# A change to a kernel

A Trainium2 kernel in raw Bass. Each change is traced through the code before it is run; then its result is given, and at the end why.

## The inputs

From the reference program:

~~~python
D_MODEL = 1024
BATCH = 1
SEQ = 256
DEPTH = 1
HEAD_DIM = 64
A_Q_HEADS = 8
A_KV_HEADS = 2
A_WINDOW = 128
B_GROUPS = ((128, 1), (512, 4), (2048, 16))
B_HEADS_PER_GROUP = 8
A_WIDTH = A_Q_HEADS * HEAD_DIM
B_WIDTH = B_HEADS_PER_GROUP * HEAD_DIM
N_BRANCHES = 2
N_BUCKETS = 32
MAX_DISTANCE = 1024
REL_HEADS = A_Q_HEADS + len(B_GROUPS) * B_HEADS_PER_GROUP
PROJ_SIZES = (A_WIDTH, A_KV_HEADS * HEAD_DIM, A_KV_HEADS * HEAD_DIM,
              len(B_GROUPS) * B_WIDTH, len(B_GROUPS) * B_WIDTH, len(B_GROUPS) * B_WIDTH,
              A_WIDTH, B_WIDTH, N_BRANCHES * D_MODEL)
IN_WIDTH = sum(PROJ_SIZES)
EPS = 1e-6
NEG_INF = -1e30
DEPTH_2 = 2
BRANCH_W = D_MODEL // 2
N_BRANCH = 3
NSA_HEADS = 8
NSA_GROUPS = 2
NSA_HPG = NSA_HEADS // NSA_GROUPS
NSA_DH = BRANCH_W // NSA_HEADS
NSA_KV = NSA_GROUPS * NSA_DH
CMP_BLOCK = 32
CMP_STRIDE = 16
CMP_HIDDEN = 2 * NSA_DH
SEL_BLOCK = 64
SEL_TOPK = 8
WINDOW = 512
Q_BLOCK = 128
RET_HEADS = 4
RET_DK = RET_DV // 2
def setup_inputs(seed=0):
    out = dict(first_inputs(seed))
    for name, value in second_inputs(seed + 1).items():
        if name != "x":
            out[name + "_2"] = value
    return out
def setup_inputs(seed=0):
    import zlib
    import numpy as np
    out = dict(_drawn_inputs(seed))
    spreads = {}
    factors = {'norm_gain': 8.0,
     'q_norm_a': 8.0,
     'k_norm_a': 8.0,
     'q_norm_b': 8.0,
     'k_norm_b': 8.0,
     'sink_a': 8.0,
     'b_merge': 8.0,
     'cmp_pe_k_2': 29.328,
     'ret_gn_2': 23.12,
     'conv_b_2': 162.706,
     'conv_ln_b_2': 51.696,
     'rel_table_2': 8.0,
     'norm_mix_2': 8.0,
     'cmp_w1_k_2': 8.0,
     'cmp_w2_k_2': 8.0,
     'cmp_pe_v_2': 8.0,
     'cmp_w1_v_2': 8.0,
     'cmp_w2_v_2': 8.0,
     'conv_w_2': 5.464,
     'conv_ln_g_2': 50.353,
     'norm_mlp_2': 8.0}
    for name, (base, spread) in spreads.items():
        noise = np.random.default_rng([zlib.crc32(name.encode()), seed]).standard_normal(out[name].shape)
        drawn = base * np.exp(spread * noise) if base else spread * noise
        out[name] = jnp.asarray(drawn.astype(out[name].dtype))
    for name, factor in factors.items():
        out[name] = (out[name] * factor).astype(out[name].dtype)
    return out
~~~

## The kernel

This version passes the check below. Parts that the changes do not touch are left out, as marked.

~~~python
from contextlib import ExitStack
import itertools
import numpy as np
import concourse.bass as bass
from concourse import mybir
F32 = mybir.dt.float32
F32R = mybir.dt.float32r
ALU = mybir.AluOpType
ACT = mybir.ActivationFunctionType
AX = mybir.AxisListType
P = 128
TOKENS, D = 256, 1024
NB = TOKENS // P
KC = D // P
HD = 64
H = 8
HALF = 4 * 512
PAIRS = [0, 4, 1, 5, 2, 6, 3, 7]
SLOTS = 6
HI_SLOTS = 3
EPS = 1e-6
MASKED = -1e30
LAYERS = 2
GROUPS = ((128, 1), (512, 4), (2048, 16))
N_CMP, CMP_STRIDE, CMP_LEN = 15, 16, 32
# ... lines 26 to 28 left out
TOEP = 3 * P
RUN = 2 * P
A_ROW, B_ROW = 2 * 3 * RUN, 2 * 5 * RUN
ROW = A_ROW + B_ROW + 512
# ... lines 33 to 64 left out
LAYER_HALVES = halves_of(LAYER_PANELS, ())
N_HALVES = len(LAYER_HALVES)
BY_TRANSFER = [f"{p}/1" for p in LAYER_WIDE[2:]]
BY_COLUMNS = ("cb", "ca", "k4", "q", *[f"ff{i}" for i in range(FF_PANELS)])
def transposed(name):
    return [f"{name}{b}" for b in range(NB)]
def by_columns(name):
    return [f"{name}{b}{i}" for i in range(2) for b in range(NB)]
# ... lines 73 to 142 left out
            elif e not in ("V", "O", "E", "N", "X", "h", "cmpN", "ro0", "ro1"):
                out.append(e)
    return out
BIAS_AT = {("qa", KC - 1): 0, **{("kava", k): k + 1 for k in range(KC)}}
FIRST_TILES = (by_columns("x") + [f"bias{i}" for i in range(9)]
# ... lines 148 to 154 stand in the diff
def used_before(name, halves):
    i = [h for h, _ in halves].index(name)
# ... lines 157 to 162 stand in the diff
        self.at, count = {}, list(self.before)
        start = sum(self.before)
        for i, n in enumerate(names):
            b = (start + i) % buffers
            self.at[n] = (b, count[b])
            count[b] += 1
        self.after = count
        self.each = [c - b for c, b in zip(count, self.before)]
class Part:
    def __init__(self, tiles, panels, halves, high, names, l):
        self.turns = dict(tile=tiles, panel=panels, half=halves, high=high)
        self.halves = names
        self.l = l
    def turn(self, kind, name):
        t = self.turns[kind]
        b, before = t.at[name]
        return b, before if self.l is None else self.l * t.each[b] + before
TILES_1 = Turns(FIRST_TILES, TILES)
PANELS_1 = Turns(FIRST_PANELS, 2)
HALVES_1 = Turns([h for h, _ in FIRST_HALVES], SLOTS)
TILES_2 = Turns(LAYER_TILES, TILES, TILES_1.after)
PANELS_2 = Turns(LAYER_PANELS, 2, PANELS_1.after)
HALVES_2 = Turns([h for h, _ in LAYER_HALVES], SLOTS, HALVES_1.after)
HIGH_1 = Turns([h for h, _ in FIRST_HALVES], HI_SLOTS)
HIGH_2 = Turns([h for h, _ in LAYER_HALVES], HI_SLOTS, HIGH_1.after)
# ... lines 188 to 193 left out
def area_map(sizes):
    at, end = {}, 0
    for name, size in sizes:
        at[name] = (end, end + size)
# ... lines 198 to 211 left out
def within(name, skip, size):
    at = AREA_2[name][0] + skip
# ... lines 214 to 225 left out
LOW_OF_BRANCH = (AREA_2["yc"], AREA_2["brT_lo"], within("L", 0, 1024))
# ... lines 227 to 232 left out
def block_kernel(nc, a, out):
    ctx = ExitStack()
    with ctx:
        def sb(name, *shape):
            return ctx.enter_context(nc.sbuf_tensor(name, [P, *shape], F32))
        def sem(name):
            return ctx.enter_context(nc.semaphore(name))
# ... lines 240 to 247 left out
        tok = sb("tok", NB, D)
# ... lines 249 to 259 left out
        panel = [ctx.enter_context(nc.psum_tensor(f"panel{i}", [P, 2, 512], F32)) for i in range(2)]
        heads_out = ctx.enter_context(nc.psum_tensor("heads_out", [P, 2, TOKENS], F32))
# ... lines 262 to 264 left out
        def head_bias(kind, head, odd):
            at, n = (0, 3) if kind == "A" else (A_ROW, 5)
            return bass.AP(tensor=bias_rows.tensor, offset=head * ROW + at + odd * (n * RUN + 1),
                           ap=[[2, P // 2], [RUN, n], [1, P]])
        def backwards(start, n, step=1, end=TOEP):
            first = end - 1 - start
            last = first - (n - 1) * step
# ... lines 272 to 280 left out
        def parts(name, at, n):
            s = name[0] + at
# ... lines 283 to 286 left out
        def st(s, *shape):
            n = int(np.prod(shape))
            v = stat[:, s:s + n]
            if len(shape) == 2:
                v = v.rearrange("p (a b) -> p a b", a=shape[0])
            return v
        ss, rstd = st(0, 2), st(2, 2)
        hs, hr = st(4, 2, 8), st(20, 2, 8)
        mxs = [st(36, 2, 3), st(224, 2, 3)]
# ... lines 296 to 298 left out
        cmx, cden, coef_c = st(122, 2, 8), st(138, 2, 8), st(154, 2, 8)
        half_power = stat[:, 170:178]
        bns, bna = sb("bns", 8, 6), sb("bna", 8, 2)
        brs = st(178, 2, 4)
        cns, cna, crs = sb("cns", 2, 6), sb("cna", 2, 2), st(186, 2)
        coef = stat[:, 190:222].rearrange("p (b u) -> p b u", b=2)
        zero = stat[:, 222:223]
# ... lines 306 to 311 stand in the diff
        loaded = sem("identity_and_first_gains_loaded")
        table_loaded = sem("bias_tables_loaded")
        onehot_loaded = sem("bucket_rows_loaded")
        table_parts = sem("bias_table_parts_ready")
        rope_loaded = sem("rotation_loaded")
# ... lines 317 to 341 left out
        squares = sem("row_squares_ready")
# ... lines 343 to 390 left out
        ret_ready = sem("retention_output_ready")
        branch_ready = sem("conv_branch_ready")
        cross_kept = sem("cross_products_kept")
        squares_high = sem("high_part_of_squares_ready")
        squares_full = sem("squares_of_relu_whole")
# ... lines 396 to 402 stand in the diff
        stored = sem("output_stored")
        taken = sem("operands_taken")
        block = ctx.enter_context(nc.Block())
        part_1 = Part(TILES_1, PANELS_1, HALVES_1, HIGH_1, FIRST_HALVES, None)
        def layer(l):
# ... lines 408 to 412 left out
        def wait_done(eng, sems, part, kind, name):
            b, before = part.turn(kind, name)
            eng.wait_ge(sems[b], before + 1)
            return b
        def wait_used(eng, part, name):
            p = dict(part.halves)[name]
            if p.startswith("cmpH"):
                wait_done(eng, tile_done, part, "tile", p)
            elif last_half(name, p, part.halves):
                wait_done(eng, panel_done, part, "panel", p)
            else:
                n = used_before(name, part.halves)
# ... lines 425 to 439 left out
        def round_half(act, part, n):
            if past_end(part, n):
                return
            name, slot, before, hi = places(part, n)
            if n >= HI_SLOTS:
                wait_used(act, part, part.halves[n - HI_SLOTS][0])
            act.wait_ge(half_loaded[slot], before * 16 + 16)
            w = width_of(name)
            if part.l is None and n == 0:
                act.activation(ring_lo[:, SLOTS + hi, 0:w // 2], ring[:, slot, 0:w // 2], ACT.Copy).then_inc(first_high, 1)
                act.activation(ring_lo[:, SLOTS + hi, w // 2:w], ring[:, slot, w // 2:w], ACT.Copy).then_inc(high_ready, 1)
                return
            act.activation(ring_lo[:, SLOTS + hi, 0:w], ring[:, slot, 0:w], ACT.Copy).then_inc(high_ready, 1)
            if by_transfer(part, n):
                act.activation(ring_lo[:, slot, 0:w], ring[:, slot, 0:w], ACT.Copy, scale=-1.0).then_inc(negated, 1)
# ... lines 455 to 458 left out
        def lows_by_vector(part, n):
            if part.l is None:
                return min(n + 1, len(FIRST_HALVES)) + sum(h not in BY_TRANSFER for h, _ in LAYER_HALVES[:max(0, n + 1 - len(FIRST_HALVES))])
            done = sum(h not in BY_TRANSFER for h, _ in LAYER_HALVES[:n + 1]) + sum(h not in BY_TRANSFER for h, _ in LAYER_HALVES[:max(0, n + 1 - N_HALVES)])
# ... lines 463 to 468 left out
        def low_half(g, part, n):
            if past_end(part, n):
                return
            name, slot, _, hi = places(part, n)
# ... lines 473 to 484 left out
            g.tensor_tensor(ring_lo[:, slot, 0:w], ring[:, slot, 0:w], ring_lo[:, SLOTS + hi, 0:w], ALU.subtract).then_inc(low_ready, 1)
# ... lines 486 to 501 left out
        def panel_of(eng, part, name):
            return panel[wait_done(eng, panel_done, part, "panel", name)]
# ... lines 504 to 518 left out
        def normalise_first(g, p):
# ... lines 520 to 522 left out
            if p < 4:
                g.tensor_tensor(den[:, :, us], den[:, :, us], sinks[:, :, us], ALU.add).then_inc(pool_step, 1)
                g.wait_ge(pool_step, next(pool_steps))
            g.tensor_tensor(c, den[:, :, us], minus_one.unsqueeze(2).broadcast_to([P, NB, 2]), ALU.pow).then_inc(pool_step, 1)
# ... lines 527 to 537 left out
        def normalise_layer(g, l, p):
# ... lines 539 to 542 left out
            g.tensor_tensor(c, den[:, :, us], minus_one.unsqueeze(2).broadcast_to([P, NB, 2]), ALU.pow).then_inc(pool_step, 1)
# ... lines 544 to 552 left out
        def _(sp):
            sorted_x = a["x"].rearrange("(i b s) d -> b i s d", b=NB, s=2)
            sp.dma_start(x[:, 0, :], sorted_x[0]).then_inc(x_loaded[0], 16)
            sp.dma_start(x[:, 1, :], sorted_x[1]).then_inc(x_loaded[1], 16)
            def load_half(part, name, source):
                i = [h for h, _ in part.halves].index(name)
                slot = part.turn("half", name)[0]
                if i >= SLOTS:
                    wait_used(sp, part, part.halves[i - SLOTS][0])
                w = width_of(name)
                sp.dma_start(ring[:, slot, 0:w], source[:, 0:w]).then_inc(half_loaded[slot], 16)
# ... lines 564 to 571 left out
            for copy in range(2):
                tabs = one("tabs")[BUCKETS * copy:BUCKETS * (copy + 1), :]
                sp.dma_start(tabs[:, 0:32], a["rel_bias"]).then_inc(table_loaded, 16)
                sp.dma_start(tabs[:, 32:40], a["rel_table"]).then_inc(table_loaded, 16)
            for i in range(3, SLOTS):
                load_first(i)
            sp.dma_start(rope[:, :, :, :], a["rope"]).then_inc(rope_loaded, 16)
            sp.dma_start(par[:, :], a["par"][0]).then_inc(par_loaded, 16)
            for i in range(SLOTS, 20):
                load_first(i)
            sp.wait_ge(rows_stored, 16 * 3)
            Es = one("E").rearrange("p (s j) -> p s j", s=2)
            def load_bias(n):
                if n >= 2:
                    sp.wait_ge(E_used, n - 1)
# ... lines 587 to 591 left out
                else:
                    for odd in range(2):
                        sp.dma_start(Es[odd:P:2, n % 2, 0:5 * P], head_bias("B", n - 4, odd)).then_inc(E_loaded[n % 2], 16)
# ... lines 595 to 614 left out
            sp.wait_ge(y_low, 4)
            sp.dma_start(x[:, :, :], a["x"].rearrange("(b p) d -> p b d", p=P)).then_inc(x_again, 16)
            sp.wait_ge(group_done, 2 * 4)
            sp.dma_start(two("En").rearrange("p (h j) -> p h j", h=H), toeplitz()).then_inc(En_loaded, 16)
            sp.dma_start(two("gain"), a["gains"][0].partition_broadcast(P)).then_inc(gain_loaded, 16)
            wait_done(sp, panel_done, part_1, "panel", "br01")
            sp.dma_start(decay[:, :, :], a["decay"]).then_inc(decay_loaded, 16)
            for i in range(SLOTS):
                name = LAYER_HALVES[i][0]
                slot = HALVES_2.at[name][0]
                wait_used(sp, part_1, FIRST_HALVES[len(FIRST_HALVES) - SLOTS + i][0])
                sp.dma_start(ring[:, slot, :], a["w_layers"][i]).then_inc(half_loaded[slot], 16)
            for l in range(LAYERS):
                part = layer(l)
                for i, (name, p) in enumerate(LAYER_HALVES):
                    if i >= SLOTS:
                        load_half(part, name, a["w_layers"][l * N_HALVES + i])
                    if name == "down0/6":
                        sp.wait_ge(squared, l * 8 + 8)
                        sp.dma_start(two("gain"), a["gains"][l + 1].partition_broadcast(P)).then_inc(gain_loaded, 16)
                if l == LAYERS - 1:
                    continue
                b, before = part.turn("panel", "ff71")
                sp.wait_ge(panel_done[b], before + 1)
                sp.dma_start(par[:, :], a["par"][l + 1]).then_inc(par_loaded, 16)
                for i in range(SLOTS):
                    name = LAYER_HALVES[i][0]
                    slot = HALVES_2.at[name][0]
# ... lines 643 to 652 stand in the diff
                sp.wait_ge(half_loaded[s], 16 * (HALVES_2.after[s] + (LAYERS - 1) * HALVES_2.each[s]))
        @block.tensor
        def _(pe):
            def tile_for(part, name):
                b, before = part.turn("tile", name)
                if part.l is not None or before:
                    pe.wait_ge(tile_evicted[b], before)
                return tile[b], tile_done[b]
            def panel_for(part, name):
                b, before = part.turn("panel", name)
# ... lines 663 to 665 left out
            def wait_evicted(part, name):
                b, before = part.turn("tile", name)
                pe.wait_ge(tile_evicted[b], before + 1)
            def tile_after(part, name, names):
                for n in names:
                    if part.turn("tile", n)[0] != part.turn("tile", name)[0]:
                        wait_evicted(part, n)
                return tile_for(part, name)
# ... lines 674 to 682 left out
            def parts_of(part, name):
                return ring_lo[:, SLOTS + part.turn("high", name)[0], :], ring_lo[:, part.turn("half", name)[0], :]
            def both_parts(part, name):
                wait_parts(part, name)
                low, high = part.turn("half", name)[0], SLOTS + part.turn("high", name)[0]
                return ring_lo[:, low:high + 1:high - low, :]
            def rows_out(part, name, of, halves, width=512, plan=None, step=None, ready=None, after={}, by_block=False):
                ps, done = panel_for(part, name)
                for i, half in enumerate(halves):
                    if ready:
                        ready(i)
# ... lines 694 to 697 left out
                    hi, lo = (w[:, 0:4 * width].rearrange("p (k n) -> p k n", k=4) for w in parts_of(part, half))
                    if half != "qa/0" and not (by_block and i == len(halves) - 1):
                        def high_weights(k, b):
                            for t in of:
                                pe.matmul(ps[:, b, 0:width], t[:, 4 * i + k, b * P:(b + 1) * P], hi[:, k, :], start=(i == k == 0 and t is of[0]),
                                          stop=False)
                        def low_weights(k, b):
                            return pe.matmul(ps[:, b, 0:width], of[0][:, 4 * i + k, b * P:(b + 1) * P], lo[:, k, :], start=False,
                                             stop=(i == len(halves) - 1 and k == 3))
                        for quarter in range(4):
                            if quarter < 2:
                                for n in range(3):
                                    high_weights((3 * quarter + n) // 2, (3 * quarter + n) % 2)
                            elif quarter == 2:
                                for b in range(NB):
                                    high_weights(3, b)
# ... lines 714 to 716 left out
                            else:
                                for k in range(1, 4):
                                    for b in range(NB):
                                        mm = low_weights(k, b)
                                mm.then_inc(done if i == len(halves) - 1 else half_used, 1)
                            if plan:
                                for e in plan[name, 4 * i + quarter]:
                                    step(*e)
                            if 4 * i + quarter in after:
                                after[4 * i + quarter]()
# ... lines 727 to 739 stand in the diff
                        if half == "qa/0" and k == 2:
                            pe.wait_ge(low_ready, 1)
                        for b in range(NB):
                            high, low = (t[:, 4 * i + k, b * P:(b + 1) * P] for t in of)
                            pe.matmul(ps[:, b, 0:width], high, hi[:, k, :], start=first, stop=False)
                            pe.matmul(ps[:, b, 0:width], high, lo[:, k, :], start=False, stop=False)
                            mm = pe.matmul(ps[:, b, 0:width], low, hi[:, k, :], start=False, stop=last)
                        if last:
                            mm.then_inc(done, 1)
                        elif k == 3:
                            mm.then_inc(half_used, 1)
# ... lines 751 to 755 left out
            def columns_out(part, name):
                ps, done = panel_for(part, name)
                for i in range(2):
                    hi, lo = (w.rearrange("p (k n) -> p k n", k=KC) for w in wait_parts(part, f"{name}/{i}"))
                    for m in range(2):
                        cols, to = slice(m * P, (m + 1) * P), ps[:, i, m * TOKENS:(m + 1) * TOKENS]
                        for k in range(KC):
                            pe.matmul(to, hi[:, k, cols], hT_hi[:, k, :], start=(k == 0), stop=False)
                            pe.matmul(to, hi[:, k, cols], hT_lo[:, k, :], start=False, stop=False)
                            mm = pe.matmul(to, lo[:, k, cols], hT_hi[:, k, :], start=False, stop=(k == KC - 1))
                    mm.then_inc(half_used if i == 0 else done, 1)
            def wide_columns_out(part, i, groups=1, before_last=None, after={}):
                n = KC // groups
                for group in range(groups):
                    if group:
                        before_last()
                    for j in range(2):
                        name = f"ff{i}{j}"
                        if group == 0:
                            ps, done = panel_for(part, name)
                        else:
                            b, _ = part.turn("panel", name)
                            ps, done = panel[b], panel_done[b]
                        hi, lo = (w.rearrange("p (k n) -> p k n", k=KC) for w in wait_parts(part, f"ff{i}/{j}"))
                        for m in range(2):
# ... lines 781 to 785 left out
                            for k in chunks:
                                mm = pe.matmul(ps[:, m, 0:TOKENS], lo[:, k, cols], hT_hi[:, k, :], start=False, stop=(k == KC - 1),
                                               skip_group_check=True)
                            if group == 0 and 2 * j + m in after:
                                after[2 * j + m]()
                        if group == groups - 1:
                            mm.then_inc(done, 1)
            def turn(part, name, source, n=4, rows=P):
                ps, done = tile_for(part, name)
                for i in range(n):
                    mm = pe.transpose(ps[0:rows, i * P:(i + 1) * P], source(i), ident[:, :])
                mm.then_inc(done, 1)
            def turn_columns(part, name, rows, i, ready, base):
                pe.wait_ge(ready, base + (i + 1))
# ... lines 800 to 829 left out
            def head_bias_row(i):
# ... lines 831 to 834 left out
                ps, done = tile_for(part, f"bias{i}")
                pe.matmul(ps[0:H, :], tabs[:, t * H:(t + 1) * H], onehot[:, i, :], start=True, stop=True).then_inc(done, 1)
# ... lines 837 to 842 left out
            for n, p in enumerate(FIRST_PANELS[:10]):
# ... lines 844 to 846 left out
                rows_out(part, p, of_h, two_halves(p), 256 if p == "kava" else 512,
                         ready=(lambda i: columns_ready(part, "x", i)) if p == "qa" else None, after=between)
# ... lines 849 to 915 left out
            def outputs_first(p):
# ... lines 917 to 928 left out
                PT = one("PT").rearrange("p (s g b k t) -> p s g b k t", s=2, g=2, b=2, k=2)
# ... lines 930 to 954 left out
            for l in range(LAYERS):
# ... lines 956 to 972 left out
                PR = two("PR").rearrange("p (h n) -> p h n", h=RET_H)
# ... lines 974 to 1040 left out
                def outputs_layer(p):
# ... lines 1042 to 1048 left out
                    PT = two("PT").rearrange("p (s j) -> p s j", s=2)
# ... lines 1050 to 1142 left out
        def _(act):
# ... lines 1144 to 1233 left out
            def step_first(e, u, g=0):
# ... lines 1235 to 1243 left out
                elif e == "T":
                    kind, h, n = units[u]
                    PT = one("PT").rearrange("p (s g j) -> p s g j", s=2, g=2)[:, u % 2]
# ... lines 1247 to 1322 left out
            for l in range(LAYERS):
# ... lines 1324 to 1345 left out
                def exp_layer(u):
# ... lines 1347 to 1349 left out
                    act.activation(L[:, P:3 * P], L[:, P:3 * P], ACT.Exp, bias=negmax[:, 1, u:u + 1],
                                   accum_out=den[:, 1, u:u + 1]).then_inc(probs, 1)
                def step_layer(e, u, g=0):
# ... lines 1353 to 1365 left out
                    elif e == "T":
                        kind, h, _ = units[u]
                        PT = two("PT").rearrange("p (s j) -> p s j", s=2)[:, u % 2]
# ... lines 1369 to 1378 left out
                    elif e == "cmpFv":
                        act.wait_ge(hid_in, l + 1)
                        act.activation(two("ht"), two("hy"), ACT.Tanh, scale=GELU_C).then_inc(hid_tanh, 1)
# ... lines 1382 to 1404 left out
                    elif e == "cz":
                        for b in range(NB):
                            ps = tile_of(act, part, f"cz{b}")
                            for c in range(4):
                                i = act.activation(z[:, c, b * P:(b + 1) * P], ps[:, c * P:(c + 1) * P], ACT.Identity,
                                                   scale=lnh[:, 0, c:c + 1], bias=lnh[:, 1, c:c + 1])
# ... lines 1411 to 1413 left out
                def wide_out(p):
                    if p != "qkr":
                        ps = panel_of(act, part, p)
                        for b in range(NB):
                            if p == "vr":
                                act.activation(two("vr").rearrange("p (b n) -> p b n", b=2)[:, b, :], ps[:, b, :], ACT.Identity,
                                               scale=rstd[:, b:b + 1]).then_inc(panel_sem(part, p), 1)
# ... lines 1421 to 1477 left out
                round_after(act, part, *[f"down0/{i}" for i in range(FF_PANELS)], "down1/0", "down1/1")
                if l < LAYERS - 1:
                    for b in range(NB):
                        evict_next(part, 0, b)
                round_after(act, part, *[f"down1/{i}" for i in range(2, FF_PANELS - 1)])
                if l < LAYERS - 1:
                    finish_next(part)
                round_after(act, part, f"down1/{FF_PANELS - 1}")
            unused = two("sq")[:, 0:512]
            act.wait_ge(x_updated, X_UPDATES - 1)
            for b in range(NB):
# ... lines 1489 to 1500 stand in the diff
            v.memset(one("tabs")[2 * BUCKETS:2 * BUCKETS + 1, :], 1.0).then_inc(pad_ready, 1)
            v.memset(zero, 0.0).then_inc(pad_ready, 1)
            v.memset(low, -3.0e38).then_inc(pad_ready, 1)
            v.memset(half_power, -0.5).then_inc(pad_ready, 1)
# ... lines 1505 to 1509 left out
            v.tensor_tensor(fold[0:4 * N_CMP, :], ident[0:4 * N_CMP, 0:2 * N_CMP], ident[0:4 * N_CMP, 2 * N_CMP:4 * N_CMP], ALU.add)
            def bias_table_parts():
                whole, split = one("tabs"), parts(AREA_1["tabs_parts"], 0, 40)
                first_copy, second_copy, mask = slice(0, BUCKETS), slice(BUCKETS, 2 * BUCKETS), slice(2 * BUCKETS, 2 * BUCKETS + 1)
# ... lines 1514 to 1536 left out
            def outputs_low_first(i):
                v.wait_ge(y_high, i + 1)
                hi, lo = (t[:, 2 * (i % 2):2 * (i % 2) + 2, :] for t in first_branch_parts(i // 2))
                v.tensor_tensor(lo, outputs_of_first(i).rearrange("p (c t) -> p c t", c=2), hi, ALU.subtract).then_inc(y_low, 1)
# ... lines 1541 to 1553 left out
            def low_tile(part, name, i, b, scale):
                ps = tile_of(v, part, f"{name}{b}{i}")
                ks, bs = slice(4 * i, 4 * i + 4), slice(b * P, (b + 1) * P)
                if part.l is None:
                    lo, of, hi = sorted_columns(hT_lo, i, b), ps[:, :].rearrange("p (c i s) -> p c i s", c=4, s=2), sorted_columns(hT_hi, i, b)
                else:
                    lo, of, hi = hT_lo[:, ks, bs], ps[:, :].rearrange("p (c t) -> p c t", c=4), hT_hi[:, ks, bs]
                v.scalar_tensor_tensor(lo, of, scale, hi, ALU.mult, ALU.subtract).then_inc(tile_sem(part, f"{name}{b}{i}"), 1)
# ... lines 1562 to 1591 left out
            def logits_group(u, g):
# ... lines 1593 to 1602 left out
                for b in range(NB):
                    init = first[:, 12 + h:13 + h] if kind == "A" else low
                    if g == 0:
                        at = backwards(P * (1 - b), TOKENS, end=TOEP * (1 + (u % 2 if kind == "A" else 0)))
                    else:
                        at = backwards(0, TOKENS, end=5 * P)
# ... lines 1609 to 1631 left out
            def first_panel_out(n, p):
                if n < len(NORMED):
                    nh = 2 if p == "kava" else 8
                    for b in range(NB):
# ... lines 1636 to 1638 left out
                        v.tensor_reduce(hs[:, b, 0:nh], squares_of[:, b, 0:nh * HD].rearrange("p (h d) -> p h d", d=HD),
                                        AX.X, ALU.add).then_inc(head_sum, 1)
# ... lines 1641 to 1659 left out
                elif p in ("ga", "gb"):
# ... lines 1661 to 1663 left out
                    to = one("sga" if p == "ga" else "sgb").rearrange("p (b n) -> p b n", b=2)
# ... lines 1665 to 1702 left out
            def merge(part, branches, mgt, base, last_branch=None):
                for i in range(branches):
                    for c in range(2):
                        ps = panel_of(v, part, f"br{i}{c}")
                        cs = slice(c * 512, (c + 1) * 512)
# ... lines 1708 to 1726 left out
            def add_columns(part, name, c, scale=None, split=False, ready=None):
                ps = panel_of(v, part, name)
                cs = slice(c * 512, (c + 1) * 512)
                for b in range(NB):
                    if scale is None:
                        v.tensor_tensor(x[:, b, cs], x[:, b, cs], ps[:, b, :], ALU.add).then_inc(panel_sem(part, name), 1)
                    else:
                        v.scalar_tensor_tensor(x[:, b, cs], ps[:, b, :], scale[:, b:b + 1], x[:, b, cs], ALU.mult, ALU.add)\
# ... lines 1735 to 1738 left out
                    if ready:
                        v.drain().then_inc(ready, 1)
                v.drain().then_inc(x_updated, 1)
            def gain_columns(part, c, b):
                cs = slice(c * 512, (c + 1) * 512)
                v.tensor_tensor(tok[:, b, cs], x[:, b, cs], two("gain")[:, cs], ALU.mult).then_inc(h_ready, 1)
            def next_low(part, c):
                bd = 1 if part.l is None else part.l + 2
                for b in range(NB):
                    v.wait_ge(x_high, 4 * bd + 2 * c + b + 1)
                    ps = tile_of(v, part, f"n{b}{c}")
                    ks, bs = slice(4 * c, 4 * c + 4), slice(b * P, (b + 1) * P)
                    v.tensor_tensor(hT_lo[:, ks, bs], ps[:, :].rearrange("p (c t) -> p c t", c=4), hT_hi[:, ks, bs],
                                    ALU.subtract).then_inc(tile_sem(part, f"n{b}{c}"), 1)
            def finish():
                last = layer(LAYERS - 1)
                gain = two("gain")
# ... lines 1756 to 1775 stand in the diff
                    v.wait_ge(gain_loaded, 16 * (1 if part.l is None else part.l + 2))
                    for b in range(NB):
                        gain_columns(part, 0, b)
            lows_to(part, "mg3/1")
# ... lines 1780 to 1798 left out
            for l in range(LAYERS):
# ... lines 1800 to 1869 left out
                for i in range(2):
                    for g in range(2):
                        lo = kcP[:, i, g, :].rearrange("p (n j s) -> p j n s", j=8, s=2)
# ... lines 1873 to 1894 left out
                PR = two("PR").rearrange("p (h n) -> p h n", h=RET_H)
# ... lines 1896 to 2074 left out
                def conv_branch():
# ... lines 2076 to 2078 left out
                    hi, lo = parts(AREA_2["brT"], 2048, 1024), parts(LOW_OF_BRANCH[2], 0, 1024)
                    v.tensor_copy(hi, two("z"))
                    v.drain()
                    v.tensor_tensor(lo, two("z"), hi, ALU.subtract).then_inc(branch_ready, 1)
# ... lines 2083 to 2101 left out
                hi, lo = hidden_parts()
# ... lines 2103 to 2108 left out
                def add_cross(i, j):
                    ps = panel_of(v, part, f"ff{i}{j}")
                    to = sq[:, i % 2, j, :].rearrange("p (m t) -> p m t", m=2)
                    v.wait_ge(cross_kept, l * 16 + (2 * i + j + 1))
                    v.tensor_tensor(to, to, ps[:, :, 0:TOKENS], ALU.add).then_inc(panel_sem(part, f"ff{i}{j}"), 2)
# ... lines 2114 to 2143 left out
        def _(g):
            def inverse_root(to, of, scale, out_sem, shape_power):
                g.sem_inc(taken, 1)
                g.tensor_scalar(to, of, scale, EPS, ALU.mult, ALU.add).then_inc(pool_step, 1)
                g.wait_ge(pool_step, next(pool_steps))
                g.tensor_tensor(to, to, shape_power, ALU.pow).then_inc(out_sem, 1)
# ... lines 2150 to 2152 left out
            g.wait_ge(squares, 2)
            inverse_root(rstd, ss, 1.0 / D, rstd_root, half_power[:, 0:2])
            g.wait_ge(rstd_root, 1)
            g.tensor_scalar(rstd_half, rstd, 0.5, None, ALU.mult).then_inc(rstd_ready, 1)
# ... lines 2157 to 2167 left out
            def add_low(l, names):
                for half in names:
# ... lines 2170 to 2173 left out
                    g.dma_start(ring_lo[:, slot, 0:w], a["w_layers"][l * N_HALVES + i][:, 0:w], accum_op=ALU.add).then_inc(low_added[slot], 16)
            for l in range(LAYERS):
                g.wait_ge(squares, l * 4 + 4)
                inverse_root(rstd, ss, 1.0 / D, rstd_root, half_power[:, 0:2])
                g.wait_ge(rstd_root, l + 2)
                g.tensor_scalar(rstd_half, rstd, 0.5, None, ALU.mult).then_inc(rstd_ready, 1)
                vsg, before = layer(l).turn("panel", "vsg")
                g.wait_ge(panel_evicted[vsg], before * 2 + 2)
                g.tensor_scalar(two("gt"), two("gt"), 1.0, None, ALU.add)
                g.drain().then_inc(gates_ready, 1)
                for (p, s), steps in LAYER_PLAN.items():
                    for e, u, *_ in steps:
# ... lines 2186 to 2189 left out
                    elif (p, s) == RET_ROOT_AT:
                        g.wait_ge(ret_stats, l + 1)
                        inverse_root(brs[:, :, :], bna[:, :, 1:2].rearrange("p (b h) o -> p b (h o)", b=2), 1.0, ret_rstd,
                                     half_power[:, 0:4].unsqueeze(1).broadcast_to([P, 2, 4]))
                    elif (p, s) == CONV_ROOT_AT:
                        g.wait_ge(conv_stats, l + 1)
# ... lines 2196 to 2210 stand in the diff
    large = 8 + (np.log(nf / np.float32(8)) / np.float32(np.log(1024 / 8)) * np.float32(8)).astype(np.int32)
    return (rel > 0) * 16 + np.where(n < 8, n, np.minimum(large, 15))
def causal_bucket(dist):
    n = np.maximum(dist, 0)
# ... lines 2215 to 2217 left out
def position_table():
# ... lines 2219 to 2231 left out
    for i, (window, dilation) in enumerate(GROUPS):
# ... lines 2233 to 2259 left out
def pack(inputs):
# ... lines 2261 to 2270 left out
    for c in range(2):
        cs = slice(512 * c, 512 * c + 512)
# ... lines 2273 to 2275 left out
    halves = {p: chunks(c) for p, c in cols.items()}
    w_first = np.stack([pad_half(halves[p][int(n.split("/")[1])]) for n, p in FIRST_HALVES])
    w_layers, par = [], []
    for l in range(LAYERS):
        w = f["w_in_2"][l]
        at = dict(kc=512, vc=640, ks=768, vs=896, kw=1024, vw=1152)
# ... lines 2282 to 2289 left out
        for c in range(2):
            cs = slice(512 * c, 512 * c + 512)
# ... lines 2292 to 2300 left out
        halves = {p: column_chunks(c) if p in BY_COLUMNS else chunks(c) for p, c in cols.items()}
# ... lines 2302 to 2335 left out
~~~

## The check

Each version is built for the chip and then run in the instruction-level simulator with its race detector on. The run must end, and the outputs must be finite and agree with the reference within bounds. A version can fail by a data race, a semaphore race, a deadlock, NaN or inf, wrong values, a read of memory that it has not written, or a refusal by the build. The simulator fills memory that was never written with NaN and refuses most reads of bytes that still belong to an earlier tile.

## Change 1, to the kernel above

~~~diff
--- before.py
+++ after.py
@@ -148,7 +148,7 @@
                + [t for p in NORMED for t in transposed(p)] + plan_tiles(FIRST_PLAN, units_first())
                + by_columns("m") + by_columns("n"))
 LAYER_TILES = (["rs"] + plan_tiles(LAYER_PLAN, units_layer())
-               + by_columns("m") + by_columns("z") + by_columns("n"))
+               + by_columns("m") + by_columns("z") + by_columns("n") + ["end"])
 def last_half(name, p, halves):
     i = [h for h, _ in halves].index(name)
     return p.startswith("cmpH") or all(q != p for _, q in halves[i + 1:])
@@ -157,6 +157,7 @@
     return sum(not last_half(h, p, halves) for h, p in halves[:i])
 PADS = 5
 X_UPDATES = 2 * (1 + 2 * LAYERS)
+LAST_SPLIT = 384
 class Turns:
     def __init__(self, names, buffers, before=None):
         self.before = before or [0] * buffers
@@ -306,6 +307,7 @@
         low = stat[:, 223:224]
         rstd_sq = st(232, 2)
         ss_last = st(238, 2)
+        ss_parts = st(252, 4)
         rstd_half = st(234, 2)
         minus_one = st(236, 2)
         coef_of_spans = stat[:, 240:252].rearrange("p (i u j) -> p i u j", i=2, j=3)
@@ -396,7 +398,10 @@
         y_high = sem("high_part_of_outputs_ready")
         squared = sem("squares_of_relu_ready")
         first_block_done = sem("first_block_of_last_panel_done")
+        last_half_done = sem("second_half_of_second_block_done")
         last_columns = sem("last_columns_of_result_ready")
+        last_squares = sem("squares_of_last_columns_ready")
+        last_sum = sem("sum_of_last_squares_ready")
         last_root = sem("last_row_rstd_ready")
         result_high = sem("first_half_of_result_ready")
         result_ready = sem("second_half_of_result_ready")
@@ -643,10 +648,9 @@
                     wait_used(sp, part, LAYER_HALVES[len(LAYER_HALVES) - SLOTS + i][0])
                     sp.dma_start(ring[:, slot, :], a["w_layers"][l * N_HALVES + (N_HALVES + i)]).then_inc(half_loaded[slot], 16)
             for b in range(NB):
-                for c, ready in enumerate((result_high, result_ready)):
-                    cs = slice(c * 512, (c + 1) * 512)
-                    sp.wait_ge(ready, b + 1)
-                    sp.dma_start(out.rearrange("(b p) d -> b p d", p=P)[b][:, cs], tok[:, b, cs]).then_inc(stored, 16)
+                cs = slice(LAST_SPLIT, D)
+                sp.wait_ge(result_ready, b + 1)
+                sp.dma_start(out.rearrange("(b p) d -> b p d", p=P)[b][:, cs], tok[:, b, cs]).then_inc(stored, 16)
             sp.wait_ge(stored, 64)
             sp.wait_ge(par_loaded, 16 * LAYERS)
             for s in range(SLOTS):
@@ -727,13 +731,16 @@
                         continue
                     if by_block and i == len(halves) - 1:
                         wait_parts(part, half)
-                        for b in range(NB):
+                        second, _ = tile_for(part, "end")
+                        for b, cs, to, ended in ((0, slice(0, 512), ps[:, 0, :], first_block_done), (1, slice(0, 256), ps[:, 1, 0:256], done),
+                                                 (1, slice(256, 512), second[:, 0:256], last_half_done)):
+                            own = cs.start > 0
                             for k in range(4):
                                 high, low = (t[:, 4 * i + k, b * P:(b + 1) * P] for t in of)
-                                pe.matmul(ps[:, b, 0:width], high, hi[:, k, :], start=False, stop=False)
-                                pe.matmul(ps[:, b, 0:width], high, lo[:, k, :], start=False, stop=False)
-                                mm = pe.matmul(ps[:, b, 0:width], low, hi[:, k, :], start=False, stop=(k == 3))
-                            mm.then_inc(done if b else first_block_done, 1)
+                                pe.matmul(to, high, hi[:, k, cs], start=(own and k == 0), stop=False, skip_group_check=True)
+                                pe.matmul(to, high, lo[:, k, cs], start=False, stop=False, skip_group_check=True)
+                                mm = pe.matmul(to, low, hi[:, k, cs], start=False, stop=(k == 3), skip_group_check=True)
+                            mm.then_inc(ended, 1)
                         continue
                     for k in range(4):
                         first, last = i == 0 and k == 0, i == len(halves) - 1 and k == 3
@@ -1489,12 +1496,19 @@
                 if b:
                     act.wait_ge(squares, 4 * LAYERS + 2 + b)
                 act.activation(unused, x[:, b, 0:512], ACT.Square, scale=D ** -0.5, accum_out=ss[:, b:b + 1]).then_inc(squares, 1)
-            for b in range(NB):
-                act.wait_ge(last_columns, b + 1)
-                act.wait_ge(squares, 4 * LAYERS + 4 + b)
-                act.activation(unused, x[:, b, 512:D], ACT.Square, scale=D ** -0.5, accum_out=ss_last[:, b:b + 1]).then_inc(squares, 1)
+            pieces = ((0, 512, 1024), (1, 512, 768), (1, 768, 1024))
+            for n, (b, s, e) in enumerate(pieces):
+                act.wait_ge(last_columns, n + 1)
+                if n:
+                    act.wait_ge(last_squares, n)
+                act.activation(unused[:, 0:e - s], x[:, b, s:e], ACT.Square, scale=D ** -0.5, accum_out=ss_parts[:, n:n + 1])\
+                   .then_inc(last_squares, 1)
+                if n == 1:
+                    continue
                 act.wait_ge(last_root, b + 1)
-                act.activation(tok[:, b, 0:512], tok[:, b, 0:512], ACT.Identity, scale=rstd[:, b:b + 1]).then_inc(result_high, 1)
+                act.activation(tok[:, b, 0:LAST_SPLIT], tok[:, b, 0:LAST_SPLIT], ACT.Identity, scale=rstd[:, b:b + 1]).then_inc(result_high, 1)
+                act.wait_ge(result_high, b + 1)
+                act.dma_start(out.rearrange("(b p) d -> b p d", p=P)[b][:, 0:LAST_SPLIT], tok[:, b, 0:LAST_SPLIT]).then_inc(stored, 16)
         @block.vector
         def _(v):
             part = part_1
@@ -1756,20 +1770,32 @@
                 v.wait_ge(gain_loaded, 16 * (LAYERS + 1))
                 for b in range(NB):
                     v.tensor_tensor(tok[:, b, 0:512], x[:, b, 0:512], gain[:, 0:512], ALU.mult)
+                v.wait_ge(squares, 4 * LAYERS + 4)
+                v.tensor_scalar(ss, ss, 1.0, EPS, ALU.mult, ALU.add)
                 v.drain()
                 buffer = panel[last.turn("panel", "down1")[0]]
-                for b in range(NB):
-                    if b == 0:
-                        v.wait_ge(first_block_done, 1)
+                def last_piece(b, s, e, of, to):
+                    v.scalar_tensor_tensor(x[:, b, s:to], of, rstd_sq[:, b:b + 1], x[:, b, s:to], ALU.mult, ALU.add)
+                    v.drain().then_inc(last_columns, 1)
+                    v.tensor_tensor(tok[:, b, s:e], x[:, b, s:e], gain[:, s:e], ALU.mult)
+                    v.drain()
+                def last_rows(b, piece):
+                    v.wait_ge(last_squares, piece + 1)
+                    if b:
+                        v.tensor_scalar(ss_last[:, b:b + 1], ss_parts[:, piece:piece + 1], ss[:, b:b + 1], ss_parts[:, 1:2], ALU.add, ALU.add)
                     else:
-                        panel_of(v, last, "down1")
-                    v.scalar_tensor_tensor(x[:, b, 512:D], buffer[:, b, :], rstd_sq[:, b:b + 1], x[:, b, 512:D], ALU.mult, ALU.add)
-                    v.drain().then_inc(last_columns, 1)
-                    v.tensor_tensor(tok[:, b, 512:D], x[:, b, 512:D], gain[:, 512:D], ALU.mult)
-                    v.drain()
-                for b in range(NB):
+                        v.tensor_scalar(ss_last[:, b:b + 1], ss_parts[:, piece:piece + 1], ss[:, b:b + 1], None, ALU.add)
+                    v.drain().then_inc(last_sum, 1)
                     v.wait_ge(last_root, b + 1)
-                    v.tensor_scalar(tok[:, b, 512:D], tok[:, b, 512:D], rstd[:, b:b + 1], None, ALU.mult).then_inc(result_ready, 1)
+                    v.tensor_scalar(tok[:, b, LAST_SPLIT:D], tok[:, b, LAST_SPLIT:D], rstd[:, b:b + 1], None, ALU.mult).then_inc(result_ready, 1)
+                v.wait_ge(first_block_done, 1)
+                last_piece(0, 512, 1024, buffer[:, 0, :], 1024)
+                last_rows(0, 0)
+                panel_of(v, last, "down1")
+                last_piece(1, 512, 768, buffer[:, 1, :], 1024)
+                v.wait_ge(last_half_done, 1)
+                last_piece(1, 768, 1024, tile[last.turn("tile", "end")[0]][:, 0:256], 1024)
+                last_rows(1, 2)
             def next_columns(part, name, c, scale=None):
                 add_columns(part, name, c, scale, split=c == 1)
                 if c == 0:
@@ -2196,15 +2222,9 @@
                         inverse_root(crs, cna[:, :, 1], 1.0, conv_rstd, half_power[:, 0:2])
                 g.wait_ge(squares, l * 4 + 6)
                 inverse_root(rstd, ss, 1.0 / D, rstd_ready, half_power[:, 0:2])
-            g.wait_ge(squares, 4 * LAYERS + 4)
-            g.tensor_scalar(ss, ss, 1.0, EPS, ALU.mult, ALU.add)
-            g.drain()
             for b in range(NB):
-                at = slice(b, b + 1)
-                g.wait_ge(squares, 4 * LAYERS + 4 + b + 1)
-                g.tensor_tensor(ss_last[:, at], ss_last[:, at], ss[:, at], ALU.add)
-                g.drain()
-                g.tensor_tensor(rstd[:, at], ss_last[:, at], half_power[:, 0:1], ALU.pow).then_inc(last_root, 1)
+                g.wait_ge(last_sum, b + 1)
+                g.tensor_tensor(rstd[:, b:b + 1], ss_last[:, b:b + 1], half_power[:, 0:1], ALU.pow).then_inc(last_root, 1)
 def t5_bucket(rel):
     n = np.abs(rel)
     nf = np.maximum(n, 8).astype(np.float32)
~~~

### Trace

1. Inventory, in diff order.
- `LAYER_TILES` gains `"end"` as its last name. This feeds `TILES_2`, and so `at`, `each` and `after` of one PSUM tile buffer.
- `LAST_SPLIT = 384` is new. `ss_parts = st(252, 4)` takes columns 252..255 of `stat`.
- Three semaphores are new: `last_half_done`, `last_squares`, `last_sum`.
- SP stores only columns 384..1023 per block, and ScalarE stores 0..383.
- `rows_out` with `by_block` splits the last half of block 1: columns 0..255 stay in the panel, 256..511 go to tile `"end"`.
- ScalarE squares three pieces into `ss_parts`, and scales and stores 0..383.
- VectorE `finish` computes the sums with EPS, and three `last_piece` calls.
- GpSimd keeps only the `pow`.

2. `stored`. SP increments 16 for each of two blocks and ScalarE 16 for each of two blocks: 32 + 32 = 64, as `sp.wait_ge(stored, 64)` asks. The DMA of ScalarE follows `act.wait_ge(result_high, b + 1)`, raised by the activation itself, so its source has been written. The column ranges 0..383 and 384..1023 do not overlap. Counts agree.

3. Does ScalarE scale `tok[:, b, 0:384]` after `tok` is written? VectorE writes `tok[:, b, 0:512]`, then `v.drain()`, and only later reaches `last_columns`, `last_sum` and through GpSimd `last_root`. ScalarE waits `last_root >= b + 1`. Covered by that chain. VectorE scales 384..1023 of the same `tok`, a disjoint range.

4. Sums. `ss` receives EPS after `v.wait_ge(squares, 4 * LAYERS + 4)`, that is 12, which is the count of both first-half squares. For b = 0: `ss_last = ss_parts[0] + ss[0]`. For b = 1: `ss_parts[2] + ss[1] + ss_parts[1]`. The two pointer scalars are both fp32. `last_squares` is 1 before the first and 3 before the second, one producer in order, so pieces 0, 1, 2 are all present. The scale `D ** -0.5` squared makes each piece a mean contribution. Arithmetic is consistent. `stat`'s width is in left-out lines.

5. Values of block 1. Its panel bank holds the earlier halves over all 512 columns, plus the last half over 0..255. `last_piece(1, 512, 768, buffer[:, 1, :], 1024)` adds that whole bank to `x[:, 1, 512:1024]`. Then `last_piece(1, 768, 1024, tile..., 1024)` adds the remaining product to 768..1023. Is anything counted twice? The partial sum of 256..511 is added once and the rest once. Total is right. While VectorE rewrites 768..1023, ScalarE reads only 512..767.

6. PSUM during those reads. `done` comes with the last matmul into `ps[:, 1, 0:256]`, and later PE writes go to the tile, another bank. The panel is not written again. The PSUM page of the Trainium skill permits a synchronised read in the middle of an accumulation group, so the columns without a final stop matmul are readable on hardware. The new group opens with `start=(own and k == 0)`: only the tile's bank is cleared. For `own` in the second piece, `cs.start` is 0, so it does not restart the panel. Good.

7. Now the tile's turn. `second, _ = tile_for(part, "end")` calls `b, before = part.turn("tile", name)` and then `pe.wait_ge(tile_evicted[b], before)`. For a layer, `turn` returns `self.l * t.each[b] + before`. So `each[b]` must equal the number of evictions that one layer really makes on buffer b. Does layer 0 evict an `"end"`?

The producer is only inside `if by_block and i == len(halves) - 1`. The call that sets `by_block` is left out. However, `first_block_done` has the single consumer `v.wait_ge(first_block_done, 1)` in `finish`, and the `last_half_done` consumer is likewise only `finish`, on `last = layer(LAYERS - 1)`. If layer 0 ran the split too, its columns 256..511 of block 1 would never be added by `add_columns`, which reads only `ps[:, b, :]` of the panel, and `first_block_done >= 1` would be met a layer early. So the split belongs to the last layer. Even were it run in layer 0, no printed line of the change evicts `"end"`: no `tile_sem(part, "end")` increment exists, and the unchanged left-out lines cannot name a tile that did not exist before.

8. Counts by hand. Let b be the buffer of `"end"`, F the value `TILES_1.after[b]`, and m the layer's tiles on b without `"end"`. Before the change `each[b] = m`, and after it m + 1. Layer 0: first tile on b waits for F, and evictions rise to F + m at the layer's end. Layer 1, first tile on b: `turn` gives 1 * (m + 1) + F, so the PE waits `tile_evicted[b] >= F + m + 1`. Only F + m increments have been made. The next increment must come from evicting a layer-1 tile of b, which waits for its `tile_done` from the PE. `tile_done` counts are shifted as well: `wait_done` asks for `before + 1`, one more than the PE has produced.

Could another increment supply the missing one? Evictions on b are those of `tile_sem` for named tiles; each evictor in layer 1 first waits for its own tile. In the passing kernel the counts equalled m per layer, with `wait_ge` exact on reuse. No extra one is visible. The PE stops at the first layer-1 tile on b.

9. A second, independent stop at `"end"` itself. PSUM has 8 banks: `panel` takes 2 × 2 = 4, `heads_out` takes 2 × 256 × 4 = 2048 bytes, one bank. At most 3 remain for tiles. The last names are `n00, n10, n01, n11, end`. With 3 buffers `"end"` shares with `n10`; with 2, with `n10` and `n00`. The last layer does not make the `n` tiles on ScalarE: `evict_next` and `finish_next` stand under `if l < LAYERS - 1`. So `before` for `"end"` counts an eviction of `n10` that never comes in layer 1. Even with layer 0 settled, the PE would wait there.

10. The remaining places. GpSimd's `pow` follows `last_sum`, raised by a drain, and `rstd[:, b:b + 1]` is a column that its earlier readers have left behind through the chain. `unused` is rewritten with a wait on `last_squares` between pieces; the first piece's wait on `last_columns` follows VectorE's wait on `squares` at 12. No earlier fault shows.

11. Weighing. The end-of-kernel rearrangement is sound in ordering and arithmetic. The new tile name is counted once per layer but is neither produced nor evicted in layer 0, and its turn also counts the last layer's unmade `n` tiles. The first is met at layer 1's first use of that buffer, on every schedule, before any of the changed tail runs. The forecast is a hang: PE waits on `tile_evicted`, the evicting engine waits on `tile_done`. The residual doubt lies in the left-out definitions of `tile_sem` and `layer`.

Verdict before the run: it deadlocks (chance of passing: 6 in 100).

### Result

The version deadlocked.

~~~text
DeadlockException: Deadlock detected!
simulate(): machine quiescent with 7 timeline(s) still parked — deadlock:
  Core 0: PE waits for ACT, ACT waits for PE.
  Core 0: PE is stuck at I-4812 (EventSemaphore, just before kernel.py:970): tile2_evicted (Sem141) is 51 and must be >= 52. ACT I-8353 (Activation, kernel.py:1379) would add 1, but comes 37 instructions after I-8298, where ACT is stuck; 20 more instructions would add to it.
  Core 0: ACT is stuck at I-8298 (EventSemaphore, just before kernel.py:457): half_used (Sem124) is 50 and must be >= 51. PE I-4864 (Matmult, kernel.py:772) would add 1, but comes 51 instructions after I-4812, where PE is stuck; 28 more instructions would add to it.
  Core 0: PL is stuck at I-11166 (TensorScalarPtr, kernel.py:2208): panel0_evicted (Sem144) is 64 and must be >= 70. ACT I-8328 (Activation, kernel.py:1347) would add 1, but comes 20 instructions after I-8298, where ACT is stuck; 29 more instructions would add to it.
  Core 0: SP is stuck at I-357 (DMACopy, kernel.py:568): half_used (Sem124) is 50 and must be >= 51. PE I-4864 (Matmult, kernel.py:772) would add 1, but comes 51 instructions after I-4812, where PE is stuck; 28 more instructions would add to it.
  Core 0: DVE is stuck at I-10165 (TensorCopy, kernel.py:1845): tile2_done (Sem138) is 51 and must be >= 53. PE I-4814 (Matmult, kernel.py:970) would add 1, but comes 2 instructions after I-4812, where PE is stuck; 20 more instructions would add to it.
~~~

## Trying a fix

Step 8 found this: PE's wait for tile2_evicted (Sem141), at 51 against 52, is the layer-1 count made one too high by `"end"`; DVE's tile2_done wait for 53 is shifted likewise. Step 9's unmade `n10` turn needs curing too, so the split borrows layer 1's unused `n00`.

~~~diff
--- before.py
+++ after.py
@@ -149,5 +149,5 @@
                + by_columns("m") + by_columns("n"))
 LAYER_TILES = (["rs"] + plan_tiles(LAYER_PLAN, units_layer())
-               + by_columns("m") + by_columns("z") + by_columns("n") + ["end"])
+               + by_columns("m") + by_columns("z") + by_columns("n"))
 def last_half(name, p, halves):
     i = [h for h, _ in halves].index(name)
@@ -732,5 +732,5 @@
                     if by_block and i == len(halves) - 1:
                         wait_parts(part, half)
-                        second, _ = tile_for(part, "end")
+                        second, _ = tile_for(part, "n00")
                         for b, cs, to, ended in ((0, slice(0, 512), ps[:, 0, :], first_block_done), (1, slice(0, 256), ps[:, 1, 0:256], done),
                                                  (1, slice(256, 512), second[:, 0:256], last_half_done)):
@@ -1795,5 +1795,5 @@
                 last_piece(1, 512, 768, buffer[:, 1, :], 1024)
                 v.wait_ge(last_half_done, 1)
-                last_piece(1, 768, 1024, tile[last.turn("tile", "end")[0]][:, 0:256], 1024)
+                last_piece(1, 768, 1024, tile[last.turn("tile", "n00")[0]][:, 0:256], 1024)
                 last_rows(1, 2)
             def next_columns(part, name, c, scale=None):
~~~

Each layer's tile count returns to what it really evicts. `n00` is the first of the names the last layer likely leaves unmade, so its `before` counts only tiles already evicted, and nothing reuses the bank afterwards. `last_half_done` orders the read. The remaining risk is the tail that never ran: reading the unstopped columns 256..511 of the panel, or a left-out user of `n00` in layer 1. Both look unlikely. Chance of passing: 87 in 100.

The patched version stopped with an error in the simulator.

~~~text
RuntimeError: Attempt to read from psum tensor panel0 but that data is in the middle of an accumulation group. 
~~~

### A second try, on top of the first

The deadlock is gone; a fault it hid now shows. The message names panel0, neither line nor columns. `finish` reads `buffer[:, 1, :]`, all 512 columns, after `done`, but change 1 ends that bank's group with `stop=(k == 3)` over 0..255 only. Columns 256..511 were last written by the earlier half with stop false, so their group stays open unless the last half's stop closes it. Whether a stop with `skip_group_check=True` closes a group begun without it is also not printed. A repair here can close all 512 columns before the read, without adding a product twice. Here the panel's last matmul, `low` by `hi` at k = 3, covers the full width and stops without the skip; the tile leaves that product out and stops one matmul earlier. Block 0 and the tile drop the skip as ordinary groups.

~~~diff
--- before.py
+++ after.py
@@ -738,7 +738,11 @@
                             for k in range(4):
                                 high, low = (t[:, 4 * i + k, b * P:(b + 1) * P] for t in of)
-                                pe.matmul(to, high, hi[:, k, cs], start=(own and k == 0), stop=False, skip_group_check=True)
-                                pe.matmul(to, high, lo[:, k, cs], start=False, stop=False, skip_group_check=True)
-                                mm = pe.matmul(to, low, hi[:, k, cs], start=False, stop=(k == 3), skip_group_check=True)
+                                narrow = b == 1 and not own
+                                pe.matmul(to, high, hi[:, k, cs], start=(own and k == 0), stop=False, skip_group_check=narrow)
+                                mm = pe.matmul(to, high, lo[:, k, cs], start=False, stop=(own and k == 3), skip_group_check=narrow)
+                                if k < 3:
+                                    mm = pe.matmul(to, low, hi[:, k, cs], start=False, stop=False, skip_group_check=narrow)
+                                elif not own:
+                                    mm = pe.matmul(ps[:, b, 0:width], low, hi[:, k, :], start=False, stop=True)
                             mm.then_inc(ended, 1)
                         continue
~~~

Bank 1 now ends with one full-width stop before `done`, and block 0 ends as it did in the passing kernel. For columns 256..511 the panel supplies one k = 3 product and the tile the other eleven, so each counts once. The risk is the group check: narrow accumulations lie inside a wide open group, under the skip, and a left-out rule might still object. Faults further down the unrun tail are possible but none shows. Chance of passing: 84 in 100.

The patched version passed the check.

The deadlock and the refused read are both gone, the change's overlap stays, and the patch cures the kernel; it was not run on a chip. Dropping the skip and widening the stop came in one patch, so "so their group stays open" is unproven. "Each layer's tile count returns to what it really evicts" is false for the last layer, whose planned `n` tiles go unevicted. That layer's free `n00` was a guess at left-out lines.

## Why change 1 failed

A per-layer count must equal the evictions really made in each layer that a later turn counts: the code's `self.l * t.each[b] + before` assumes it for all layers before the one that waits. Before the change the last layer's unmade `n` tiles did no harm, since no later turn counted them. `n00` is safe for the same reason: its predecessor on the three buffers is `z10`, which precedes the `n` tiles.

The refused read has another rule. The simulator must see a group of panel0 end before `finish` reads it. Change 1 did two things there: it put `skip_group_check=True` on every matmul of the last half, block 0 included, and it let the last stop of bank 1 cover only columns 0..255. Before it, that half stopped each block over the full width without the skip. The runs do not separate the two.

The counting rule comes from the code. A chip runs the same waits, so it would hang too (not run).

The trace in hindsight. Step 8 decided the first fault: F + m is 51, and the wait asks F + m + 1 = 52. False in step 8: "one more than the PE has produced"; DVE asks 53 against 51, two more. Also false in step 8: "In the passing kernel the counts equalled m per layer"; by step 9's guard on the `n` tiles, the last layer evicts fewer. False in step 9: "with 2, with `n10` and `n00`"; the order `n00, n10, n01, n11, end` gives `n01` and `n00`. The buffer count is 3: tile2 exists and three banks remain, so `n10` is the shared name.

Step 9's second stop was not reached; the patched version lacks it, since `n00` does not count `n10`. Step 7 inferred from consumers, because the caller setting `by_block` is left out; 51 against 52 shows only that layer 0 evicted no `"end"`.

Step 6 asked only what the hardware permits. The Trainium skill's PSUM page allows a synchronised read inside a group, yet the simulator refused one of panel0, so the step missed how the check follows group marks and what the skip does to them. The same page gives `last_mm`, the mark that ends a group, no observable effect, so the second patch answers the check and cures no fault that a chip is known to meet; the deadlock was cured by the first. Step 11's wait on `tile_done` is DVE's, on `tile2_done`. The cycle that the message prints is between PE and ACT, and ACT is stuck at I-8298 on `half_used`.

To carry over. When a name is added to a list that yields per-layer semaphore counts, check that every layer whose count a later wait includes really produces and evicts that tile, and that the tiles counted before it on its buffer are made in the layer that waits. When the end of an accumulation is split, check also that the simulator sees its groups end before they are read.
